# Spreading half of the last query tile's top-k selection over the sparse-attention loop on the Vector engine

A Trainium2 kernel in raw Bass, reviewed for correctness before it was run.

## The reference

~~~python
import jax, jax.numpy as jnp
from jax import lax
import numpy as np
import math
D_MODEL = 1024
BATCH = 1
SEQ = 1024
DEPTH = 2
N_HEADS = D_MODEL // 128
QK_NOPE_DIM = 64
QK_ROPE_DIM = 32
QK_HEAD_DIM = QK_NOPE_DIM + QK_ROPE_DIM
V_HEAD_DIM = 64
ATTN_WIDTH = N_HEADS * V_HEAD_DIM
Q_LORA_RANK = D_MODEL // 4
KV_LORA_RANK = D_MODEL // 4
ROPE_THETA = 10000.0
Q_BLOCK = 128
FOURIER_WIDTH = D_MODEL // 2
FOURIER_GROUP_DIM = 128
N_FOURIER_GROUPS = FOURIER_WIDTH // FOURIER_GROUP_DIM
N_BRANCHES = 2
NORM_EPS = 1e-6
IN_WIDTH = (Q_LORA_RANK + KV_LORA_RANK + QK_ROPE_DIM + ATTN_WIDTH
            + 2 * FOURIER_WIDTH + N_BRANCHES * D_MODEL)
def _rms_norm(x, g):
    xf = x.astype(jnp.float32)
    y = xf * lax.rsqrt(jnp.mean(xf * xf, axis=-1, keepdims=True) + NORM_EPS)
    return (y * g.astype(jnp.float32)).astype(x.dtype)
def _rope_tables(seq_len, dtype):
    half = QK_ROPE_DIM // 2
    inv_freq = ROPE_THETA ** (-jnp.arange(half, dtype=jnp.float32) / half)
    pos = jnp.arange(seq_len, dtype=jnp.float32)
    ang = pos[:, None] * inv_freq[None, :]
    return jnp.cos(ang).astype(dtype), jnp.sin(ang).astype(dtype)
def _apply_rope(x, cos, sin):
    half = QK_ROPE_DIM // 2
    x1, x2 = x[..., :half], x[..., half:]
    c, s = cos[:, None, :], sin[:, None, :]
    return jnp.concatenate([x1 * c - x2 * s, x2 * c + x1 * s], axis=-1)
def _split_in(p):
    sizes = [Q_LORA_RANK, KV_LORA_RANK, QK_ROPE_DIM, ATTN_WIDTH,
             FOURIER_WIDTH, FOURIER_WIDTH, D_MODEL]
    idx = []
    acc = 0
    for s in sizes:
        acc += s
        idx.append(acc)
    return jnp.split(p, idx, axis=-1)
def _bidirectional_attention(q, k, v):
    b, h, s, dk = q.shape
    nb = s // Q_BLOCK
    scale = QK_HEAD_DIM ** -0.5
    qb = q.reshape(b, h, nb, Q_BLOCK, dk).transpose(2, 0, 1, 3, 4)
    def one_block(q_blk):
        sc = jnp.einsum('bhqd,bhkd->bhqk', q_blk, k).astype(jnp.float32) * scale
        p = jax.nn.softmax(sc, axis=-1)
        return jnp.einsum('bhqk,bhkd->bhqd', p.astype(v.dtype), v)
    o = lax.map(one_block, qb)
    return o.transpose(1, 2, 0, 3, 4).reshape(b, h, s, V_HEAD_DIM)
def _mla_branch(c_q, c_kv, k_pe, q_latent_g, kv_latent_g, w_uq, w_ukv,
                q_head_g, k_head_g, cos, sin):
    b, s, _ = c_q.shape
    q = (_rms_norm(c_q, q_latent_g) @ w_uq).reshape(b, s, N_HEADS, QK_HEAD_DIM)
    kv = (_rms_norm(c_kv, kv_latent_g) @ w_ukv).reshape(b, s, N_HEADS, QK_NOPE_DIM + V_HEAD_DIM)
    k_nope, v = kv[..., :QK_NOPE_DIM], kv[..., QK_NOPE_DIM:]
    k_pe_h = jnp.broadcast_to(k_pe[:, :, None, :], (b, s, N_HEADS, QK_ROPE_DIM))
    k = jnp.concatenate([k_nope, k_pe_h], axis=-1)
    q = _rms_norm(q, q_head_g)
    k = _rms_norm(k, k_head_g)
    q = jnp.concatenate([q[..., :QK_NOPE_DIM], _apply_rope(q[..., QK_NOPE_DIM:], cos, sin)], axis=-1)
    k = jnp.concatenate([k[..., :QK_NOPE_DIM], _apply_rope(k[..., QK_NOPE_DIM:], cos, sin)], axis=-1)
    o = _bidirectional_attention(q.transpose(0, 2, 1, 3), k.transpose(0, 2, 1, 3),
                                 v.transpose(0, 2, 1, 3))
    return o.transpose(0, 2, 1, 3).reshape(b, s, ATTN_WIDTH)
def _fourier_branch(u):
    b, s, _ = u.shape
    ug = u.astype(jnp.float32).reshape(b, s, N_FOURIER_GROUPS, FOURIER_GROUP_DIM)
    f = jnp.real(jnp.fft.fft2(ug, axes=(1, 3), norm='ortho'))
    return f.reshape(b, s, FOURIER_WIDTH).astype(u.dtype)
def first_inputs(seed: int = 0) -> dict:
    key = jax.random.key(seed)
    ks = jax.random.split(key, 14)
    L, D = DEPTH, D_MODEL
    def nrm(k, shape, fan_in):
        return jax.random.normal(k, shape, jnp.float32) * fan_in ** -0.5
    def gain(k, shape):
        return 1.0 + 0.05 * jax.random.normal(k, shape, jnp.float32)
    return {
        "x": jax.random.normal(ks[0], (BATCH, SEQ, D), jnp.float32),
        "norm_g": gain(ks[1], (L, D)),
        "w_in": nrm(ks[2], (L, D, IN_WIDTH), D),
        "q_latent_g": gain(ks[3], (L, Q_LORA_RANK)),
        "kv_latent_g": gain(ks[4], (L, KV_LORA_RANK)),
        "w_uq": nrm(ks[5], (L, Q_LORA_RANK, N_HEADS * QK_HEAD_DIM), Q_LORA_RANK),
        "w_ukv": nrm(ks[6], (L, KV_LORA_RANK, N_HEADS * (QK_NOPE_DIM + V_HEAD_DIM)), KV_LORA_RANK),
        "q_head_g": gain(ks[7], (L, QK_HEAD_DIM)),
        "k_head_g": gain(ks[8], (L, QK_HEAD_DIM)),
        "w_attn_proj": nrm(ks[9], (L, ATTN_WIDTH, D), ATTN_WIDTH),
        "w_fourier_proj": nrm(ks[10], (L, FOURIER_WIDTH, D), FOURIER_WIDTH),
        "b_merge": 0.1 * jax.random.normal(ks[11], (L, N_BRANCHES, D), jnp.float32),
        "w_out": nrm(ks[12], (L, D, D), D) * (2 * DEPTH) ** -0.5,
    }
def first_block(x, norm_g, w_in, q_latent_g, kv_latent_g, w_uq, w_ukv, q_head_g,
              k_head_g, w_attn_proj, w_fourier_proj, b_merge, w_out):
    _, s, _ = x.shape
    cos, sin = _rope_tables(s, x.dtype)
    for l in range(DEPTH):
        h = _rms_norm(x, norm_g[l])
        p = h @ w_in[l]
        c_q, c_kv, k_pe, z_a, u_f, z_f, g_a, g_f = _split_in(p)
        o_a = _mla_branch(c_q, c_kv, k_pe, q_latent_g[l], kv_latent_g[l], w_uq[l], w_ukv[l],
                          q_head_g[l], k_head_g[l], cos, sin)
        y_a = (o_a * jax.nn.silu(z_a)) @ w_attn_proj[l]
        y_f = (_fourier_branch(u_f) * jax.nn.silu(z_f)) @ w_fourier_proj[l]
        m = (jax.nn.sigmoid(g_a + b_merge[l, 0]) * y_a
             + jax.nn.sigmoid(g_f + b_merge[l, 1]) * y_f)
        x = x + m @ w_out[l]
    return x
DEPTH_2 = 1
D_MIX = D_MODEL
ATT_HEADS = 8
ATT_HEAD_DIM = 64
ATT_WIDTH = ATT_HEADS * ATT_HEAD_DIM
KV_LATENT = 128
IDX_HEADS = 8
IDX_DIM = 32
TOPK_MAX = 256
SSM_WIDTH = D_MIX - ATT_WIDTH
GROUP_CH = 16
N_GROUPS = SSM_WIDTH // GROUP_CH
STATE = 64
DT_MIN = 0.001
DT_MAX = 0.1
LN_EPS = 1e-5
RMS_EPS = 1e-6
DEEPNORM_ALPHA = (2 * DEPTH_2) ** 0.25
DEEPNORM_BETA = (8 * DEPTH_2) ** -0.25
SPLITS = (ATT_WIDTH, KV_LATENT, IDX_HEADS * IDX_DIM, IDX_DIM, IDX_HEADS, ATT_WIDTH, SSM_WIDTH, SSM_WIDTH)
D_IN = sum(SPLITS)
def _split_points():
    pts, acc = [], 0
    for s in SPLITS[:-1]:
        acc += s
        pts.append(acc)
    return pts
def layer_norm(x, g, b):
    xf = x.astype(jnp.float32)
    mu = jnp.mean(xf, axis=-1, keepdims=True)
    var = jnp.mean(jnp.square(xf - mu), axis=-1, keepdims=True)
    y = (xf - mu) * lax.rsqrt(var + LN_EPS) * g.astype(jnp.float32) + b.astype(jnp.float32)
    return y.astype(x.dtype)
def rms_norm(x, g):
    xf = x.astype(jnp.float32)
    y = xf * lax.rsqrt(jnp.mean(jnp.square(xf), axis=-1, keepdims=True) + RMS_EPS)
    return y * g.astype(jnp.float32)
def dsa_attention(q, c_kv, q_idx, k_idx, w_idx, kv_g, w_uk, w_uv):
    bsz, seq, _ = q.shape
    n_sel = min(TOPK_MAX, seq // 4)
    n_blk = seq // Q_BLOCK
    c = rms_norm(c_kv, kv_g)
    qh = q.reshape(bsz, seq, ATT_HEADS, ATT_HEAD_DIM)
    q_lat = jnp.einsum('bshd,hcd->bshc', qh, w_uk).astype(jnp.float32) * (ATT_HEAD_DIM ** -0.5)
    qi = q_idx.reshape(bsz, seq, IDX_HEADS, IDX_DIM).astype(jnp.float32) * (IDX_DIM ** -0.5)
    ki = k_idx.astype(jnp.float32)
    wi = w_idx.astype(jnp.float32) * (IDX_HEADS ** -0.5)
    key_pos = jnp.arange(seq, dtype=jnp.int32)
    neg = jnp.finfo(jnp.float32).min
    def to_blocks(a):
        return jnp.moveaxis(a.reshape(bsz, n_blk, Q_BLOCK, *a.shape[2:]), 1, 0)
    def block(args):
        blk, ql_b, qi_b, wi_b = args
        q_pos = blk * Q_BLOCK + jnp.arange(Q_BLOCK, dtype=jnp.int32)
        causal = key_pos[None, :] <= q_pos[:, None]
        idx_logits = jnp.einsum('bthd,bsd->bths', qi_b, ki)
        index_score = jnp.einsum('bths,bth->bts', jax.nn.relu(idx_logits), wi_b)
        index_score = jnp.where(causal[None], index_score, neg)
        _, sel = lax.top_k(index_score, n_sel)
        valid = sel <= q_pos[None, :, None]
        c_sel = jax.vmap(lambda cb, ib: cb[ib])(c, sel)
        s = jnp.einsum('bthc,btkc->bthk', ql_b, c_sel)
        s = jnp.where(valid[:, :, None, :], s, neg)
        p = jax.nn.softmax(s, axis=-1)
        return jnp.einsum('bthk,btkc->bthc', p, c_sel)
    o_lat = lax.map(block, (jnp.arange(n_blk, dtype=jnp.int32), to_blocks(q_lat), to_blocks(qi), to_blocks(wi)))
    o_lat = jnp.moveaxis(o_lat, 0, 1).reshape(bsz, seq, ATT_HEADS, KV_LATENT)
    out = jnp.einsum('bshc,hcd->bshd', o_lat.astype(w_uv.dtype), w_uv)
    return out.reshape(bsz, seq, ATT_WIDTH).astype(q.dtype)
def _ssm_combine(e_i, e_j):
    a_i, b_i = e_i
    a_j, b_j = e_j
    return a_j * a_i, a_j * b_i + b_j
def s5_branch(u, log_dt, a_re, a_im, b_re, b_im, c_re, c_im, d_skip, w_glu, b_glu):
    bsz, seq, _ = u.shape
    f32 = jnp.float32
    u32 = u.astype(f32).reshape(bsz, seq, N_GROUPS, GROUP_CH)
    lam = lax.complex(a_re.astype(f32), a_im.astype(f32))
    dt = jnp.exp(log_dt.astype(f32))[:, None]
    a_bar = jnp.exp(lam * dt)
    b_bar = ((a_bar - 1.0) / lam)[..., None] * lax.complex(b_re.astype(f32), b_im.astype(f32))
    c_mat = lax.complex(c_re.astype(f32), c_im.astype(f32))
    bu = jnp.einsum('bsgc,gpc->bsgp', u32.astype(jnp.complex64), b_bar)
    a_seq = jnp.broadcast_to(a_bar[None, None], (1, seq, N_GROUPS, STATE))
    _, states = lax.associative_scan(_ssm_combine, (a_seq, bu), axis=1)
    y = jnp.einsum('bsgp,gcp->bsgc', states, c_mat).real + d_skip.astype(f32) * u32
    y = jax.nn.gelu(y.reshape(bsz, seq, SSM_WIDTH))
    h = jnp.einsum('bsc,ce->bse', y, w_glu.astype(f32)) + b_glu.astype(f32)
    val, gate = jnp.split(h, 2, axis=-1)
    return (val * jax.nn.sigmoid(gate)).astype(u.dtype)
def hybrid_layer(x, w_in, kv_g, w_uk, w_uv, log_dt, a_re, a_im, b_re, b_im, c_re, c_im, d_skip, w_glu, b_glu, w_out, ln_g, ln_b):
    proj = jnp.einsum('bsd,de->bse', x, w_in)
    q, c_kv, q_idx, k_idx, w_idx, gate_a, u, gate_s = jnp.split(proj, _split_points(), axis=-1)
    att = dsa_attention(q, c_kv, q_idx, k_idx, w_idx, kv_g, w_uk, w_uv)
    ssm = s5_branch(u, log_dt, a_re, a_im, b_re, b_im, c_re, c_im, d_skip, w_glu, b_glu)
    mixed = jnp.concatenate([att * jax.nn.silu(gate_a), ssm * jax.nn.silu(gate_s)], axis=-1)
    y = jnp.einsum('bse,ed->bsd', mixed, w_out)
    return layer_norm(DEEPNORM_ALPHA * x + y, ln_g, ln_b)
def second_inputs(seed: int = 0) -> dict:
    key = jax.random.key(seed)
    ks = jax.random.split(key, 19)
    f = jnp.float32
    L = DEPTH_2
    nrm = jax.random.normal
    x = nrm(ks[0], (BATCH, SEQ, D_MODEL), f)
    w_in = nrm(ks[1], (L, D_MODEL, D_IN), f) * (D_MODEL ** -0.5)
    kv_norm_g = 1.0 + 0.1 * nrm(ks[2], (L, KV_LATENT), f)
    w_uk = nrm(ks[3], (L, ATT_HEADS, KV_LATENT, ATT_HEAD_DIM), f) * (KV_LATENT ** -0.5)
    w_uv = nrm(ks[4], (L, ATT_HEADS, KV_LATENT, ATT_HEAD_DIM), f) * (KV_LATENT ** -0.5) * DEEPNORM_BETA
    log_dt = jax.random.uniform(ks[5], (L, N_GROUPS), f, minval=math.log(DT_MIN), maxval=math.log(DT_MAX))
    n = jnp.arange(STATE, dtype=f)
    a_re = -0.5 + 0.01 * nrm(ks[6], (L, N_GROUPS, STATE), f)
    a_im = jnp.pi * n + 0.01 * nrm(ks[7], (L, N_GROUPS, STATE), f)
    b_re = nrm(ks[8], (L, N_GROUPS, STATE, GROUP_CH), f) * ((2 * GROUP_CH) ** -0.5)
    b_im = nrm(ks[9], (L, N_GROUPS, STATE, GROUP_CH), f) * ((2 * GROUP_CH) ** -0.5)
    c_re = nrm(ks[10], (L, N_GROUPS, GROUP_CH, STATE), f) * ((2 * STATE) ** -0.5)
    c_im = nrm(ks[11], (L, N_GROUPS, GROUP_CH, STATE), f) * ((2 * STATE) ** -0.5)
    d_skip = nrm(ks[12], (L, N_GROUPS, GROUP_CH), f)
    w_glu = nrm(ks[13], (L, SSM_WIDTH, 2 * SSM_WIDTH), f) * (SSM_WIDTH ** -0.5)
    b_glu = 0.01 * nrm(ks[14], (L, 2 * SSM_WIDTH), f)
    w_out = nrm(ks[15], (L, D_MIX, D_MODEL), f) * (D_MIX ** -0.5) * DEEPNORM_BETA
    ln_g = 1.0 + 0.1 * nrm(ks[16], (L, D_MODEL), f)
    ln_b = 0.01 * nrm(ks[17], (L, D_MODEL), f)
    return {'x': x, 'w_in': w_in, 'kv_norm_g': kv_norm_g, 'w_uk': w_uk, 'w_uv': w_uv,
            'log_dt': log_dt, 'a_re': a_re, 'a_im': a_im, 'b_re': b_re, 'b_im': b_im,
            'c_re': c_re, 'c_im': c_im, 'd_skip': d_skip, 'w_glu': w_glu, 'b_glu': b_glu,
            'w_out': w_out, 'ln_g': ln_g, 'ln_b': ln_b}
def second_block(x, w_in, kv_norm_g, w_uk, w_uv, log_dt, a_re, a_im, b_re, b_im, c_re, c_im, d_skip, w_glu, b_glu, w_out, ln_g, ln_b):
    h = x
    for l in range(DEPTH_2):
        h = hybrid_layer(h, w_in[l], kv_norm_g[l], w_uk[l], w_uv[l], log_dt[l], a_re[l], a_im[l],
                         b_re[l], b_im[l], c_re[l], c_im[l], d_skip[l], w_glu[l], b_glu[l],
                         w_out[l], ln_g[l], ln_b[l])
    return h
def setup_inputs(seed=0):
    out = dict(first_inputs(seed))
    for name, value in second_inputs(seed + 1).items():
        if name != "x":
            out[name + "_2"] = value
    return out
def reference(
    x, norm_g, w_in, q_latent_g, kv_latent_g, w_uq, w_ukv, q_head_g, k_head_g, w_attn_proj,
    w_fourier_proj, b_merge, w_out, w_in_2, kv_norm_g_2, w_uk_2, w_uv_2, log_dt_2, a_re_2,
    a_im_2, b_re_2, b_im_2, c_re_2, c_im_2, d_skip_2, w_glu_2, b_glu_2, w_out_2, ln_g_2, ln_b_2,
):
    x = first_block(
        x, norm_g, w_in, q_latent_g, kv_latent_g, w_uq, w_ukv, q_head_g, k_head_g, w_attn_proj,
        w_fourier_proj, b_merge, w_out,
    )
    return second_block(
        x, w_in_2, kv_norm_g_2, w_uk_2, w_uv_2, log_dt_2, a_re_2, a_im_2, b_re_2, b_im_2,
        c_re_2, c_im_2, d_skip_2, w_glu_2, b_glu_2, w_out_2, ln_g_2, ln_b_2,
    )
_drawn_inputs = setup_inputs
def setup_inputs(seed=0):
    import zlib
    import numpy as np
    out = dict(_drawn_inputs(seed))
    spreads = {}
    factors = {'norm_g': 4.479,
     'q_latent_g': 8.0,
     'kv_latent_g': 8.0,
     'w_uq': 3.597,
     'w_ukv': 3.25,
     'q_head_g': 8.0,
     'k_head_g': 8.0,
     'w_attn_proj': 3.245,
     'b_merge': 8.0,
     'kv_norm_g_2': 8.0,
     'w_uk_2': 3.288,
     'w_uv_2': 2.678,
     'log_dt_2': 64.0,
     'a_re_2': 64.0,
     'a_im_2': 64.0,
     'b_re_2': 64.0,
     'b_im_2': 64.0,
     'c_re_2': 64.0,
     'c_im_2': 64.0,
     'b_glu_2': 64.0,
     'ln_b_2': 5.699}
    for name, (base, spread) in spreads.items():
        noise = np.random.default_rng([zlib.crc32(name.encode()), seed]).standard_normal(out[name].shape)
        drawn = base * np.exp(spread * noise) if base else spread * noise
        out[name] = __import__('jax').numpy.asarray(drawn.astype(out[name].dtype))
    for name, factor in factors.items():
        out[name] = (out[name] * factor).astype(out[name].dtype)
    return out
~~~

## The kernel before

This version passed the check below.

Parts that the change does not touch are left out, as marked.

~~~python
from contextlib import ExitStack
import numpy as np
import concourse.bass as bass
from concourse import mybir
ALU = mybir.AluOpType
ACT = mybir.ActivationFunctionType
AX = mybir.AxisListType
F32 = mybir.dt.float32
F32R = mybir.dt.float32r
P = 128
S = 1024
D = 1024
NT = S // P
KD = D // P
L = 2
H = 8
QL = KVL = 256
NOPE, ROPE, VD = 64, 32, 64
QK = NOPE + ROPE
HR = ROPE // 2
AW = H * VD
FW = 512
FG = FW // P
HF = S // 2 + 1
EPS = 1e-6
C_PE, C_ZA, C_U, C_ZF = 512, 544, 1056, 1568
C_GA, C_GF = 2080, 3104
H_ACT = 6
N_SPLIT = 8 + 2 * KD
UNITS = H * NT
N_ROWS = KD + 4 + 2 * KD
ROUND = [1 + 2 * NT, 2 * NT, 8, NT, 4 * NT, NT + 1, 9, NT, 8, 8, 8 * KD, 2 * NT]
FIXED = [UNITS // 2, 0, UNITS // 2, 0, UNITS, UNITS, H, 4 * H]
BANK_USES = [sum((n + 7 - b) // 8 for n in ROUND) + FIXED[b] for b in range(8)]
CHUNKS = [(3, "c"), (1, "u"), (2, "up"), (1, "dft"), (1, "za"), (1, "zf")]
CHUNKS += [(4, f"gate{m}") for m in range(KD)] + [(1, "out0"), (1, "out1")]
W_SLOTS = 2
C_COLS = QL + KVL + ROPE
W_DMAS = [sum(n for n, _ in CHUNKS[s::W_SLOTS]) for s in range(W_SLOTS)]
W_TAKES = [sum(n > 0 for n, _ in CHUNKS[s::W_SLOTS]) for s in range(W_SLOTS)]
KVC = 128
IH, ID = 8, 32
TOPK = 256
CH, NG, NST = 16, 32, 64
SW = CH * NG
CL = 8
NC = S // CL
NPAIR = NG // 2
HP = NPAIR // 4
ALPHA = 2 ** 0.25
LN_EPS = 1e-5
MASKED = -3.0e38
TAKEN = -3.4e38
C2_C, C2_GA, C2_U, C2_GS = 512, 936, 1448, 1960
NIDX = C2_GA - C2_C
S5_LOADS = 4 + 2
CHUNKS2 = ["idx", "u", "ga", "gs", "glu", "q", "out0", "out1"]
class Banks:
    def __init__(self, full, free):
        self.full, self.free = full, free
        self.n = [1] * 8
        self.layer = None
    def enter(self, layer):
        self.layer, self.start = layer, list(self.n)
    def leave(self, layers):
        assert [n - s for n, s in zip(self.n, self.start)] == BANK_USES, (self.n, self.start, BANK_USES)
        self.layer = None
        self.n = [s + layers * u for s, u in zip(self.start, BANK_USES)]
    def count(self, b):
        return self.n[b] if self.layer is None else self.layer * BANK_USES[b] + self.n[b]
    def take(self, b):
        self.n[b] += 1
        return self.count(b) - 1 if self.layer is None else self.layer * BANK_USES[b] + (self.n[b] - 1)
    def skip(self, n):
        for i in range(n):
            self.n[i % 8] += 1
class Steps:
    def __init__(self, eng, sem):
        self.eng, self.sem, self.n, self.layer, self.per = eng, sem, 0, None, 0
    def enter(self, layer, per):
        self.layer, self.per, self.start = layer, per, self.n
    def leave(self, layers):
        assert self.n - self.start == self.per, (self.n - self.start, self.per)
        self.layer, self.n = None, self.start + layers * self.per
    def done(self, ins):
        ins.then_inc(self.sem, 1)
        self.n += 1
    def wait(self):
        self.eng.wait_ge(self.sem, self.n if self.layer is None else self.layer * self.per + self.n)
    def link(self, ins):
        self.done(ins)
        self.wait()
def build(nc, a, out, dbg=None):
    with ExitStack() as ctx:
        def sb(name, shape, dt=F32):
            return ctx.enter_context(nc.sbuf_tensor(name, shape, dt))
        def sb2(name, rounded, shape):
            with nc.sbuf_tensor(name, shape, F32) as plain:
                pass
            return plain, sb(rounded, shape, F32R)
        def sem(name):
            return ctx.enter_context(nc.semaphore(name))
        PS = ctx.enter_context(nc.psum_tensor("PS", [P, 8, 512], F32))
        hT, hHi = sb2("hT", "hHi", [P, KD, S])
        R0, uHi = sb2("R0", "uHi", [P, 8, 1024])
        R1, hLo = sb2("R1", "hLo", [P, 8, 1024])
        R2a, R2aR = sb2("R2a", "R2aR", [P, 4, 1024])
        R2b = sb("R2b", [P, 4, 1024])
        R3a, R3aR = sb2("R3a", "R3aR", [P, 4, 1024])
        R3b, R3bR = sb2("R3b", "R3bR", [P, 4, 1024])
        W, WR = sb2("W", "WR", [P, W_SLOTS, KD * C_COLS])
        ident = sb("ident", [P, P])
        dft_d = sb("dft_d", [P, 2 * P])
        u_mid = sb("u_mid", [P, FG, P])
        cosT = sb("cosT", [P, NT, HR])
        sinT = sb("sinT", [P, NT, HR])
        eps = sb("eps", [P, 1])
        rows = sb("rows", [P, P])
        pT = sb("pT", [P, N_ROWS])
        gq = sb("gq", [P, QK])
        gk = sb("gk", [P, QK])
        ssx = sb("ssx", [P, NT])
        rsx = sb("rsx", [P, NT])
        ssc = sb("ssc", [P, 2 * NT])
        ssh = sb("ssh", [P, 2, NT, H])
        rsh = sb("rsh", [P, 2, NT, H])
        kpe = sb("kpe", [P, NT, ROPE])
        kro = sb("kro", [P, NT, ROPE])
        rt = sb("rt", [P, 4, NT, HR])
        rtp = sb("rtp", [P, 4, NT, HR])
        negm = sb("negm", [P, UNITS])
        rsum = sb("rsum", [P, UNITS])
        rinv = sb("rinv", [P, UNITS])
        mark = sb("mark", [P, 1])
        epsl = sb("epsl", [P, 1])
        x1 = R1
        xn = [R2a[:, t, :] if t < 4 else R2b[:, t - 4, :] for t in range(NT)]
        c_tok = R2a[:, :, :].rearrange("p a b -> p (a b)").rearrange("p (t c) -> p t c", t=NT)
        cT = R2b
        uT = R3a
        fold = R3b[:, :, :].rearrange("p a b -> p (a b)").rearrange("p (g e s) -> p g e s", g=FG, e=2)
        V = R3a[:, :, :].rearrange("p a b -> p (a b)").rearrange("p (j c) -> p j c", j=NT)
        fT = R3b
        odd = R2a[:, 0:2, :].rearrange("p a b -> p (a b)").rearrange("p (g s) -> p g s", g=FG)
        v_mid = R2a[0:1, 2, 0:512]
        r0 = R0[:, :, :].rearrange("p a b -> p (a b)")
        r1 = R1[:, :, :].rearrange("p a b -> p (a b)")
        q_tok = r0[:, 0:NT * H * QK].rearrange("p (t c) -> p t c", t=NT)
        stage = r0[:, NT * H * QK:NT * H * QK + 2 * NT * QK].rearrange("p (s t c) -> p s t c", s=2, t=NT)
        tmp = r0[:, NT * H * QK:NT * H * QK + 1024].rearrange("p (i c) -> p i c", i=2)
        k_tok = r1[:, 0:4096].rearrange("p (t h c) -> p t h c", t=NT, h=H)
        v_tok = r1[:, 4096:8192].rearrange("p (t h c) -> p t h c", t=NT, h=H)
        r2a = R2a[:, :, :].rearrange("p a b -> p (a b)")
        o_tok = r2a.rearrange("p (t c) -> p t c", t=NT)
        Pb = [R2b[:, 0, :], R2b[:, 1, :]]
        PT = [R2b[:, 2, :], R2b[:, 3, :]]
        qkT = [[R3aR[:, i, :], R3aR[:, 2 + i, :]] for i in range(2)]
        qk_lo = WR[:, 1, 0:4096].rearrange("p (i s) -> p i s", i=4)
        qkT_lo = [[qk_lo[:, i, :], qk_lo[:, 2 + i, :]] for i in range(2)]
        oT = R2b
        mT = R0
        hTmp = [R3aR[:, 2 * (k % 2), :] if k < 4 else R3aR[:, k - 4, :] for k in range(KD)]
        uwHi = [R3bR[:, 2 * i, :].rearrange("p (k c) -> p k c", k=8) for i in range(2)]
        uwLo = [R3bR[:, 2 * i + 1, :].rearrange("p (k c) -> p k c", k=8) for i in range(2)]
        wHi = [R2aR[:, 2 * i, :].rearrange("p (k c) -> p k c", k=8) for i in range(2)]
        wLo = [R2aR[:, 2 * i + 1, :].rearrange("p (k c) -> p k c", k=8) for i in range(2)]
        sg = R3a[:, :, :].rearrange("p a b -> p (a b)").rearrange("p (i c) -> p i c", c=512)
        def flat(t):
            return t[:, :, :].rearrange("p a b -> p (a b)")
        r3a, r3b, r2b, hTf = flat(R3a), flat(R3b), flat(R2b), flat(hT)
        xT = hT
        sel, at = [], 0
        for t in range(NT):
            w = (t + 1) * P
            half, lo = (r2a, at) if t < 7 else (r2b, 0)
            sel.append(half[:, lo:lo + w])
            at += w
        c2 = r2b[:, 1024:2048].rearrange("p (t c) -> p t c", t=NT)
        c2T = r2b[:, 2048:3072]
        kiz = r0[:, 0:4096].rearrange("p (i s) -> p i s", i=4)
        qiT = r3a[:, 0:2048].rearrange("p (m s) -> p m s", m=2)
        rl = [r3a[:, 2048:3072], r3a[:, 3072:4096]]
        wtok = ssh[:, 0, :, :]
        m8 = ssc[:, 0:8]
        U = r0[:, 0:4096].rearrange("p (j c) -> p j c", j=CL)
        U4 = r0[:, 0:4096].rearrange("p (g j c) -> p g j c", g=NG, j=CL)
        Y = U
        UT = r0[:, 4096:8192].rearrange("p (g c) -> p g c", g=NG)
        yT = r0[:, 4096:8192].rearrange("p (k s) -> p k s", k=4)
        prow = r3b[:, 3328:3712].rearrange("p (i c) -> p i c", i=3)
        lrow = r3b[0:NPAIR, 3712:3714]
        drow = r3b[0:NG, 3716:3716 + CH]
        craw = r3b[:, 0:1024].rearrange("p (i c) -> p i c", i=8)
        lam = r3b[:, 1024:1072].rearrange("p (i q) -> p i q", i=3)
        scr = r3b[:, 1088:1088 + 40 * NPAIR].rearrange("p (i q) -> p i q", i=40)
        CT = flat(u_mid).rearrange("p (i q c) -> p i q c", i=2, q=NPAIR)
        Bb = rt[:, :, :, :].rearrange("p a b c -> p (a b c)").rearrange("p (i q c) -> p i q c", i=2, q=NPAIR)
        Braw = r3b[:, 1728:2240].rearrange("p (i q c) -> p i q c", i=2, q=NPAIR)
        s5c = gk[:, 0:3 * NPAIR].rearrange("p (i q) -> p i q", i=3)
        apow = kpe[:, :, :].rearrange("p a b -> p (a b)").rearrange("p (i q j) -> p i q j", i=2, q=NPAIR)
        def part(t, lo, f, n=1024):
            return t[:, lo + n * (f % 2):lo + n * (f % 2) + n]
        G = [part(r3b, 0, f).rearrange("p (i q j c) -> p i q j c", i=2, q=HP, j=CL) for f in range(2)]
        st_ = [part(r3b, 0, f).rearrange("p (i q c) -> p i q c", i=2, q=HP) for f in range(2)]
        M1 = [part(r3b, 2048, f).rearrange("p (i q c) -> p i q c", i=2, q=HP) for f in range(2)]
        X = M1
        K16 = [part(r3a, 0, f)[0:CH].rearrange("p (g c) -> p g c", g=2 * HP) for f in range(2)]
        rot = [part(r3a, 0, f).rearrange("p (i q c) -> p i q c", i=2, q=HP) for f in range(2)]
        TT = [part(r3a, 2048, f).rearrange("p (g c) -> p g c", g=2 * HP) for f in range(2)]
        ca_re = [part(r2b, 3072, f, 512).rearrange("p (q i c) -> p q i c", q=HP, i=CL) for f in range(2)]
        ca_ni = [x.rearrange("p (q i c) -> p q i c", q=HP, i=CL) for x in
                 (r2a[:, 3584:4096], rtp[:, :, :, :].rearrange("p a b c -> p (a b c)"))]
        mix = R1
        DT = rinv[0:CH, 0:NG]
        dtmp = kro[0:CH, 0:2 * HP, 0:CH]
        vb = [r3b[:, 0:512], r3b[:, 512:1024]]
        gb = [r3b[:, 1024:1536], r3b[:, 1536:2048]]
# ... lines 218 to 231 left out
        xres = nc.dram_tensor("xres", (S, D), F32, kind="Internal").ap()
# ... lines 233 to 998 left out
        def _(act):
            bk = Banks(full, free)
            st = Steps(act, s_act)
            PER = NT + 2 * NT
# ... lines 1003 to 1313 left out
        def _(dve):
            bk = Banks(full, free)
            st = Steps(dve, s_dve)
            PER = 1 + NT + NT + 4 + 2 * NT + 9 + H
# ... lines 1318 to 1554 left out
            ROUNDER = 1.5 * 2.0 ** 23
# ... lines 1556 to 1570 left out
                tt(dst, p, v("eki"), ALU.mult)
            def sincos(sn, cs, z):
                n, rr, x2, p, q, m, b0, b1 = (v(i) for i in ("sn", "sr", "sx", "sp", "sq", "sm", "sb0", "sb1"))
                ts(n, z, 0.6366197723675814, ROUNDER, ALU.mult, ALU.add)
                ts(n, n, -ROUNDER, None, ALU.add)
                rest = np.pi / 2
                cur = z
                for bits in (9, 20, 31):
                    part_ = float(np.floor(rest * 2.0 ** bits) / 2.0 ** bits)
                    stt(rr, n, -part_, cur, ALU.mult, ALU.add)
                    rest -= part_
                    cur = rr
                stt(rr, n, -float(rest), rr, ALU.mult, ALU.add)
                tt(x2, rr, rr, ALU.mult)
                ts(p, x2, 1 / 362880.0, -1 / 5040.0, ALU.mult, ALU.add)
                for c in (1 / 120.0, -1 / 6.0):
                    tt(p, p, x2, ALU.mult)
                    ts(p, p, c, None, ALU.add)
                tt(p, p, x2, ALU.mult)
                tt(p, p, rr, ALU.mult)
                tt(p, p, rr, ALU.add)
                ts(q, x2, -1 / 3628800.0, 1 / 40320.0, ALU.mult, ALU.add)
                for c in (-1 / 720.0, 1 / 24.0, -0.5):
                    tt(q, q, x2, ALU.mult)
                    ts(q, q, c, None, ALU.add)
                tt(q, q, x2, ALU.mult)
                ts(q, q, 1.0, None, ALU.add)
                for src, half, bit in ((n, m, b0), (m, x2, b1)):
                    ts(half, src, 0.5, -0.25, ALU.mult, ALU.add)
                    ts(half, half, ROUNDER, None, ALU.add)
                    ts(half, half, -ROUNDER, None, ALU.add)
                    stt(bit, half, -2.0, src, ALU.mult, ALU.add)
                ts(n, b0, -1.0, 1.0, ALU.mult, ALU.add)
                ts(b1, b1, -2.0, 1.0, ALU.mult, ALU.add)
                ts(m, b0, -2.0, 1.0, ALU.mult, ALU.add)
                tt(m, m, b1, ALU.mult)
                tt(x2, p, n, ALU.mult)
                tt(rr, q, b0, ALU.mult)
                tt(x2, x2, rr, ALU.add)
                tt(sn, x2, b1, ALU.mult)
                tt(x2, q, n, ALU.mult)
                tt(rr, p, b0, ALU.mult)
                tt(x2, x2, rr, ALU.add)
                tt(cs, x2, m, ALU.mult)
            dt_, zr, zi = v("dt"), v("zr"), v("zi")
            exp(dt_, lam[:, 0, :])
            tt(zr, lam[:, 1, :], dt_, ALU.mult)
            tt(zi, lam[:, 2, :], dt_, ALU.mult)
            er, sn, cs = v("size"), v("sine"), v("cosine")
            exp(er, zr)
            sincos(sn, cs, zi)
            tt(apow[:, 0, :, 0], er, cs, ALU.mult)
            tt(apow[:, 1, :, 0], er, sn, ALU.mult)
            m1, m2 = v("m1"), v("m2")
            for n0 in (1, 2, 4):
                for j in range(n0):
                    ar, ai = apow[:, 0, :, n0 - 1], apow[:, 1, :, n0 - 1]
                    br, bi = apow[:, 0, :, j], apow[:, 1, :, j]
                    tt(m1, ar, br, ALU.mult)
                    tt(m2, ai, bi, ALU.mult)
                    tt(apow[:, 0, :, n0 + j], m1, m2, ALU.subtract)
                    tt(m1, ar, bi, ALU.mult)
                    tt(m2, ai, br, ALU.mult)
                    tt(apow[:, 1, :, n0 + j], m1, m2, ALU.add)
            for _ in range(3):
                tt(er, er, er, ALU.mult)
                tt(m1, cs, cs, ALU.mult)
                tt(m2, sn, sn, ALU.mult)
                tt(sn, sn, cs, ALU.mult)
                ts(sn, sn, 2.0, None, ALU.mult)
                tt(cs, m1, m2, ALU.subtract)
            for i, x in enumerate((er, cs, sn)):
                st.link(dve.tensor_copy(s5c[:, i, :], x))
            lr, li = lam[:, 1, :], lam[:, 2, :]
            tt(m1, lr, lr, ALU.mult)
            tt(m2, li, li, ALU.mult)
            tt(m1, m1, m2, ALU.add)
            inv, fr, fi, am = v("inv"), v("fr"), v("fi"), v("am")
            st.link(dve.reciprocal(inv, m1))
            ts(am, apow[:, 0, :, 0], -1.0, None, ALU.add)
            ai = apow[:, 1, :, 0]
            tt(m1, am, lr, ALU.mult)
            tt(m2, ai, li, ALU.mult)
            tt(fr, m1, m2, ALU.add)
            tt(fr, fr, inv, ALU.mult)
            tt(m1, ai, lr, ALU.mult)
            tt(m2, am, li, ALU.mult)
            tt(fi, m1, m2, ALU.subtract)
            tt(fi, fi, inv, ALU.mult)
            def wide(x):
                return x.unsqueeze(2).broadcast_to([P, NPAIR, CH])
            tt(Bb[:, 0], Braw[:, 0], wide(fr), ALU.mult)
            tt(Bb[:, 1], Braw[:, 0], wide(fi), ALU.mult)
            tt(Braw[:, 0], Braw[:, 1], wide(fi), ALU.mult)
            tt(Bb[:, 0], Bb[:, 0], Braw[:, 0], ALU.subtract)
            tt(Braw[:, 1], Braw[:, 1], wide(fr), ALU.mult)
            dve.tensor_tensor(Bb[:, 1], Bb[:, 1], Braw[:, 1], ALU.add).then_inc(s2_prep, 1)
            for i in range(6):
                bk.take(i)
            dve.wait_ge(s2_rows, 16 * 7)
            for t in range(NT):
                b = (6 + t) % 8
                bk.take(b)
                dve.wait_ge(free[b], bk.count(b))
                st.link(dve.reciprocal(ssx[:, t:t + 1], ssx[:, t:t + 1]))
                dve.scalar_tensor_tensor(out=c2[:, t, :], in0=c2[:, t, :], scalar=ssx[:, t:t + 1], in1=kvg,
                                         op0=ALU.mult, op1=ALU.mult).then_inc(s2_c, 1)
            for b in (7, 0):
                bk.take(b)
            st.done(dve.memset(sel[1][:, 0:P], 0.0))
            st.done(dve.tensor_copy(sel[1][:, P:2 * P], tri[:, :]))
            st.done(dve.tensor_copy(sel[0], tri[:, :]))
            for i in range((NT - 2) * IH):
                t, h = 2 + i // IH, i % IH
                b = 2 * (i % 4)
                bk.take(b)
                dve.wait_ge(free[b], bk.count(b))
                src, w = rl[i % 2][:, 0:(t + 1) * P], wtok[:, t, h:h + 1]
                if h == 0:
                    dve.tensor_scalar(sel[t], src, w, None, ALU.mult).then_inc(s2_acc, 1)
                else:
                    dve.wait_ge(s2_acc, i)
                    dve.scalar_tensor_tensor(out=sel[t], in0=src, scalar=w, in1=sel[t], op0=ALU.mult, op1=ALU.add
                                             ).then_inc(s2_acc, 1)
                if h == IH - 1:
                    dve.wait_ge(s2_acc, i + 1)
                    diag = sel[t][:, t * P:(t + 1) * P]
                    st.done(dve.tensor_tensor(diag, diag, tri[:, :], ALU.add))
            st.wait()
            def select(t, part=range(TOPK // 8)):
                for _ in part:
                    st.link(dve.max(m8, sel[t]))
                    st.link(dve.match_replace(sel[t], m8, sel[t], TAKEN))
                if TOPK // 8 - 1 not in part:
                    return
                ts(sel[t], sel[t], TAKEN, MASKED, ALU.is_gt, ALU.mult)
            def scan(f):
                p = f % 2
                dve.wait_ge(s2_w, f + 1)
                for i in range(2):
                    for q in range(HP):
                        qq = f * HP + q
                        if (i, q) == (1, HP - 1):
                            st.wait()
                        z = dve.tensor_tensor_scan(st_[p][:, i, q, :], s5c[:, 0, qq:qq + 1].broadcast_to([P, NC]),
                                                   M1[p][:, i, q, :], 0.0, ALU.mult, ALU.add)
                        if (i, q) == (1, HP - 1):
                            z.then_inc(s2_z, 1)
                        else:
                            st.done(z)
            select(2)
            select(3)
            scan(0)
            scan(1)
            select(4)
            select(5, range(0, 16))
            scan(2)
            scan(3)
            select(5, range(16, TOPK // 8))
            select(6)
            select(7)
            bk.n = list(marks["attention"])
            dve.wait_ge(s2_glu, 8)
            dve.wait_ge(s2_ln, 32)
            def att_norm(t):
                dve.wait_ge(free[2], sums2[t])
                st.link(dve.reciprocal(rinv[:, H * t:H * t + H], rsum[:, H * t:H * t + H]))
                o = arrive(7)
                dve.tensor_tensor(att[t % 2].rearrange("p (h d) -> p h d", h=H), o.rearrange("p (h d) -> p h d", h=H),
                                  rinv[:, H * t:H * t + H].unsqueeze(2).broadcast_to([P, H, VD]), ALU.mult
                                  ).then_inc(free[7], 1)
            def att_gate(t):
                o = arrive(6)
                m = mix[:, 0:4, t * P:(t + 1) * P]
                dve.tensor_tensor(m, m, o.rearrange("p (k c) -> p k c", k=4), ALU.mult).then_inc(free[6], 1)
            def residual(t, n):
                x = xt[t % 2]
                if n == 1:
                    dve.wait_ge(s2_xt[t % 2], 16 * (t // 2 + 1))
                o = arrive(6 + n)
                xx = x[:, n * 512:(n + 1) * 512]
                dve.scalar_tensor_tensor(out=xx, in0=xx, scalar=ALPHA, in1=o, op0=ALU.mult, op1=ALU.add
                                         ).then_inc(free[6 + n], 1)
                if n == 1:
                    half_free[t] = bk.count(7)
                    return
                dve.wait_ge(free[7], half_free[t])
                dve.wait_ge(free[6], bk.count(6))
                st.link(dve.tensor_reduce(ssc[:, t:t + 1], x, AX.X, ALU.add))
                ts(ssc[:, t:t + 1], ssc[:, t:t + 1], -1.0 / D, None, ALU.mult)
                dve.tensor_scalar(x, x, ssc[:, t:t + 1], None, ALU.add).then_inc(s2_r, 1)
            half_free = {}
            def layer_norm(t):
                x = xt[t % 2]
                dve.wait_ge(s2_sq, t + 1)
                st.link(dve.reciprocal(rsx[:, t:t + 1], rsx[:, t:t + 1]))
                stt(x, x, rsx[:, t:t + 1], lng, ALU.mult, ALU.mult)
                dve.tensor_tensor(x, x, lnb, ALU.add).then_inc(s2_o, 1)
            def turned(u):
                t, h = u // H, u % H
                n = min(4, t + 1)
                o = arrive(4)
                if t >= 4:
                    bk.take(5)
                dve.tensor_copy(PT2[h // 4][:, 0:n, (h % 4) * P:(h % 4 + 1) * P],
                                o[:, 0:n * P].rearrange("p (k c) -> p k c", k=n)).then_inc(free[4], 1)
            sums2 = {}
            for u in range(H * NT):
                t, h = u // H, u % H
                b = 2 * (u % 2)
                arrive(b)
                w = (t + 1) * P
                if h == H - 1:
                    sums2[t] = bk.count(b)
                if u >= 2:
                    bp = 2 * (u % 2)
                    dve.wait_ge(full[4 + (((u - 2) // H) >= 4)], bk.count(4 + (((u - 2) // H) >= 4)))
                dve.tensor_tensor_reduce(Pb2[u % 2][:, 0:w], PS[:, b:b + 2, :].rearrange("p a c -> p (a c)")[:, 0:w],
                                         sel[t], -1.0, 3.4e38, ALU.add, ALU.min, negm[:, u:u + 1]).then_inc(s2_nm, 1)
                if u >= 1:
                    turned(u - 1)
                if h == 5:
                    bk.take(6)
                if t >= 2:
                    if h == 0:
                        residual(t - 2, 0)
                    if h == 4:
                        layer_norm(t - 2)
                if t >= 1:
                    if h == 1:
                        bk.take(6)
                    if h == 2:
                        att_norm(t - 1)
                    if h == 3:
                        att_gate(t - 1)
                    if h == 6:
                        residual(t - 1, 1)
            turned(H * NT - 1)
            residual(NT - 2, 0)
            bk.take(6)
            att_norm(NT - 1)
            att_gate(NT - 1)
            layer_norm(NT - 2)
            residual(NT - 1, 1)
            residual(NT - 1, 0)
            layer_norm(NT - 1)
        @block.gpsimd
        def _(pool):
            bk = Banks(full, free)
            st = Steps(pool, s_pool)
            q3 = q_tok.rearrange("p t (h c) -> p t h c", h=H)
            pool.wait_ge(s_const, 64)
            with pool.Fori(0, L) as l:
                bk.enter(l)
                st.enter(l, 9 * H)
                for n in ROUND[:7]:
                    bk.skip(n)
                pool.wait_ge(s_hrs, l + 1)
                qs, ks = stage[:, 0], stage[:, 1]
                x1p, x2p = qs[:, :, NOPE:NOPE + HR], qs[:, :, NOPE + HR:QK]
                def over(gain, n):
                    return gain.unsqueeze(1).broadcast_to([P, NT, n])
                for h in range(H):
                    rq = rsh[:, 0, :, h:h + 1]
                    rk = rsh[:, 1, :, h:h + 1]
                    if h >= 1:
                        pool.wait_ge(full[7], bk.count(7) - 2)
                    st.link(pool.tensor_tensor(qs, q3[:, :, h, :], rq.broadcast_to([P, NT, QK]), ALU.mult))
                    st.link(pool.tensor_tensor(qs, qs, over(gq[:, :], QK), ALU.mult))
                    st.done(pool.tensor_tensor(rtp[:, 0], x1p, cosT[:, :, :], ALU.mult))
                    st.done(pool.tensor_tensor(rtp[:, 1], x2p, sinT[:, :, :], ALU.mult))
                    st.done(pool.tensor_tensor(rtp[:, 2], x2p, cosT[:, :, :], ALU.mult))
                    st.link(pool.tensor_tensor(rtp[:, 3], x1p, sinT[:, :, :], ALU.mult))
                    st.link(pool.tensor_tensor(x1p, rtp[:, 0], rtp[:, 1], ALU.subtract))
                    pool.tensor_tensor(x2p, rtp[:, 2], rtp[:, 3], ALU.add).then_inc(s_stage, 1)
                    if h >= 1:
                        pool.wait_ge(full[7], bk.count(7))
                    st.link(pool.tensor_tensor(ks[:, :, 0:NOPE], k_tok[:, :, h, :],
                                               rk.broadcast_to([P, NT, NOPE]), ALU.mult))
                    st.link(pool.tensor_tensor(ks[:, :, 0:NOPE], ks[:, :, 0:NOPE], over(gk[:, 0:NOPE], NOPE),
                                               ALU.mult))
                    pool.tensor_tensor(ks[:, :, NOPE:QK], kro[:, :, :], rk.broadcast_to([P, NT, ROPE]), ALU.mult
                                       ).then_inc(s_stage, 1)
                    for _ in range(4):
                        bk.take(7)
                for k in range(H_ACT, KD):
                    pool.wait_ge(s_hlo, l * KD + k + 1)
                    pool.tensor_tensor(hHi[:, k, :], hT[:, k, :], hLo[:, k, :].bitcast(F32), ALU.subtract
                                       ).then_inc(s_hin[1], 1)
                for b, n in enumerate(FIXED):
                    if b != 7:
                        bk.n[b] += n
                for n in ROUND[7:]:
                    bk.skip(n)
            bk.leave(L)
            st.leave(L)
            pool.wait_ge(s_xnew, L + 1)
            pool.memset(kiz, 0.0).then_inc(s2_kz, 1)
            pool.wait_ge(s2_prep, 1)
            def mul(o, x, y):
                st.done(pool.tensor_tensor(o, x, y, ALU.mult))
            def add(o, x, y, op=ALU.add):
                return pool.tensor_tensor(o, x, y, op)
            def prep(f):
                p = f % 2
                if f == 0:
                    pool.wait_ge(free[7], marks["C"][0])
                    pool.wait_ge(free[0], marks["C"][1])
                if f >= 2:
                    pool.wait_ge(full[7], marks["y", f - 2])
                qs = slice(f * HP, (f + 1) * HP)
                g = [G[p][:, i] for i in range(2)]
                tmp0 = ca_re[p]
                tmp1 = ca_ni[p]
                b4 = [Bb[:, i, qs, :].unsqueeze(2).broadcast_to([P, HP, CL, CH]) for i in range(2)]
                a4 = [apow[:, i, qs, :].unsqueeze(3).broadcast_to([P, HP, CL, CH]) for i in range(2)]
                b3 = [Bb[:, i, qs, :].unsqueeze(2).broadcast_to([P, HP, CL - 1, CH]) for i in range(2)]
                r3 = [apow[:, i, qs, CL - 2::-1].unsqueeze(3).broadcast_to([P, HP, CL - 1, CH]) for i in range(2)]
                lo = slice(0, CL - 1)
                mul(g[0][:, :, lo], b3[0], r3[0])
                mul(tmp0[:, :, lo], b3[1], r3[1])
                mul(g[1][:, :, lo], b3[0], r3[1])
                mul(tmp1[:, :, lo], b3[1], r3[0])
                st.done(pool.tensor_copy(g[0][:, :, CL - 1], Bb[:, 0, qs, :]))
                st.done(pool.tensor_copy(g[1][:, :, CL - 1], Bb[:, 1, qs, :]))
                st.wait()
                st.link(add(g[0][:, :, lo], g[0][:, :, lo], tmp0[:, :, lo], ALU.subtract))
                add(g[1][:, :, lo], g[1][:, :, lo], tmp1[:, :, lo]).then_inc(s2_G, 1)
                pool.wait_ge(s2_G, f + 1)
                c4 = [CT[:, i, qs, :].unsqueeze(2).broadcast_to([P, HP, CL, CH]) for i in range(2)]
                s4 = part(r3b, 2048, f)[:, 0:512].rearrange("p (q i c) -> p q i c", q=HP, i=CL)
                mul(ca_re[p], c4[0], a4[0])
                mul(s4, c4[1], a4[1])
                mul(ca_ni[p], c4[1], a4[0])
                st.wait()
                st.link(add(ca_re[p], ca_re[p], s4))
                mul(s4, c4[0], a4[1])
                st.wait()
                add(ca_ni[p], ca_ni[p], s4, ALU.subtract).then_inc(s2_CA, 1)
            def skip(f):
                p = f % 2
                if f >= 1:
                    pool.wait_ge(s2_K, f)
                pool.wait_ge(free[3], marks["kernel", f])
                gs = slice(2 * HP * f, 2 * HP * (f + 1))
                st.link(pool.tensor_tensor(dtmp, ident[0:CH, 0:CH].unsqueeze(1).broadcast_to([CH, 2 * HP, CH]),
                                           DT[:, gs].unsqueeze(2).broadcast_to([CH, 2 * HP, CH]), ALU.mult))
                add(K16[p][:, :, 0:CH], K16[p][:, :, 0:CH], dtmp).then_inc(s2_K, 1)
            def rotations(f):
                for p in range(2):
                    pool.wait_ge(s2_TT[p], 16 * CL * (f // 2 + 1))
                R, T = (x[:, 0:2048].rearrange("p (f i q c) -> p f i q c", f=2, i=2, q=HP) for x in (r3a, r3b))
                R0_, R1_, W0, W1 = R[:, :, 0], R[:, :, 1], T[:, :, 0], T[:, :, 1]
                def first(i):
                    return s5c[:, i, f * HP:(f + 2) * HP].rearrange("p (f q) -> p f q", f=2).unsqueeze(3)
                st.done(pool.memset(R0_[:, :, :, 0:1], 1.0))
                st.done(pool.memset(R1_[:, :, :, 0:1], 0.0))
                st.done(pool.tensor_copy(R0_[:, :, :, 1:2], first(1)))
                st.done(pool.tensor_copy(R1_[:, :, :, 1:2], first(2)))
                st.wait()
                n = 2
                while n < NC:
                    hr, hi = R0_[:, :, :, n // 2:n // 2 + 1], R1_[:, :, :, n // 2:n // 2 + 1]
                    dr, di = R0_[:, :, :, n:n + 1], R1_[:, :, :, n:n + 1]
                    t0, t1 = W0[:, :, :, 0:1], W0[:, :, :, 1:2]
                    mul(t0, hr, hr)
                    mul(t1, hi, hi)
                    mul(di, hr, hi)
                    st.wait()
                    st.done(add(dr, t0, t1, ALU.subtract))
                    st.link(add(di, di, di))
                    m = n - 1
                    br = dr.broadcast_to([P, 2, HP, m])
                    bi = di.broadcast_to([P, 2, HP, m])
                    cr, ci = R0_[:, :, :, 1:n], R1_[:, :, :, 1:n]
                    er_, ei_ = R0_[:, :, :, n + 1:2 * n], R1_[:, :, :, n + 1:2 * n]
                    w0, w1 = W0[:, :, :, 0:m], W1[:, :, :, 0:m]
                    mul(er_, cr, br)
                    mul(w0, ci, bi)
                    mul(ei_, cr, bi)
                    mul(w1, ci, br)
                    st.wait()
# ... lines 1953 to 1956 left out
            def rotate(f):
                p = f % 2
                R = rot[p]
# ... lines 1960 to 2028 left out
def kernel(**inputs):
# ... lines 2030 to 2033 left out
    for name, v in {**inputs, **tables()}.items():
        v = np.ascontiguousarray(v)
        arrays[f"in_{name}"] = v
        a[name] = nc.dram_tensor(f"in_{name}", v.shape, mybir.dt.from_np(v.dtype), kind="ExternalInput").ap()
    out = nc.dram_tensor("out_0", (1, S, D), F32, kind="ExternalOutput").ap()
# ... lines 2039 to 2042 left out
~~~

## The change

The 32 rounds of `max` and `match_replace` for query tile 7 all ran before the attention loop, although that mask is not needed until `t == 7`. The change leaves the first 16 rounds there and puts the other 16 in single steps of the loop, at the `(t, h)` pairs listed in `LATE`. The pairs avoid h = 0, 2 and 4, where the Vector engine already has `residual(t - 2, 0)`, `att_norm` or `layer_norm` work. Attention should start earlier, with the remaining rounds filling Vector idle time.

~~~diff
--- before.py
+++ after.py
@@ -53,8 +53,9 @@
 TAKEN = -3.4e38
 C2_C, C2_GA, C2_U, C2_GS = 512, 936, 1448, 1960
 NIDX = C2_GA - C2_C
 S5_LOADS = 4 + 2
+LATE = [(3, 7)] + [(t, h) for t in (4, 5, 6) for h in (1, 3, 5, 6, 7)]
 CHUNKS2 = ["idx", "u", "ga", "gs", "glu", "q", "out0", "out1"]
 class Banks:
     def __init__(self, full, free):
         self.full, self.free = full, free
@@ -1727,9 +1728,9 @@
             scan(2)
             scan(3)
             select(5, range(16, TOPK // 8))
             select(6)
-            select(7)
+            select(7, range(0, TOPK // 8 - len(LATE)))
             bk.n = list(marks["attention"])
             dve.wait_ge(s2_glu, 8)
             dve.wait_ge(s2_ln, 32)
             def att_norm(t):
@@ -1788,8 +1789,11 @@
                 dve.tensor_tensor_reduce(Pb2[u % 2][:, 0:w], PS[:, b:b + 2, :].rearrange("p a c -> p (a c)")[:, 0:w],
                                          sel[t], -1.0, 3.4e38, ALU.add, ALU.min, negm[:, u:u + 1]).then_inc(s2_nm, 1)
                 if u >= 1:
                     turned(u - 1)
+                if (t, h) in LATE:
+                    i = TOPK // 8 - len(LATE) + LATE.index((t, h))
+                    select(7, range(i, i + 1))
                 if h == 5:
                     bk.take(6)
                 if t >= 2:
                     if h == 0:
~~~

## The check

The check is the build for the chip, then a run in the instruction-level simulator with its race detector on. The run must end, and the outputs must be finite and agree with the reference within bounds. The ways it can end:

A. it passes
B. a data race: two accesses to the same memory (SBUF, PSUM or DRAM) that nothing orders, a PSUM bank conflict among them
C. a semaphore race: a wait that different increments can meet, or an increment or clear that is not ordered with a wait and can change what the wait sees
D. deadlock or hang: instructions wait on each other for ever, whether the build finds the cycle, the simulator stops, or the run times out
E. NaN or inf turns up in an output or on the way
F. wrong values: finite, but they differ from the reference by more than the check allows
G. a read of memory that was never written or still holds another tile's data, or an access out of bounds
H. the build refuses the kernel: no space, an operand or instruction that the hardware rules do not allow, or a check of the builder such as low-precision accumulation
I. the chip stops the program with an error

## The review, before the run

**Round count.** `LATE` has 1 + 3·5 = 16 entries, so the early call is `select(7, range(0, 16))`. It returns before the closing `ts`, because 31 is not in that range. The late indices run from 16 at (3,7) to 31 at (6,7). Only the last contains `TOPK // 8 - 1`, so the threshold `ts` runs once, at u = 55. The first reader of `sel[7]` is the `tensor_tensor_reduce` at u = 56. `ts` is used as a linked step throughout `sincos`, so the mask is complete and waited for. Safe.

**`sel[7]`.** It is `r2b[:, 0:1024]`. The old version needed those bytes intact until t = 7, so no other engine can be writing them in the loop. Tiles t < 7 read their own `sel[t]` in `r2a`. `c2` and `c2T` start at column 1024. Safe.

**Semaphores and banks.** `select` takes no bank and waits only on `s_dve` through `Steps`. The number of links is unchanged, only moved. No new cross-engine wait appears, so no cycle is added. Safe.

**Values.** Each late round runs `max` and then `match_replace`, both linked, with no other Vector work between them. `residual` likewise runs its reduce, scale and add together. In program order neither sees the other's scratch, and the selected set is the same. No new read of unwritten memory, shape or instruction form appears.

**The scratch `m8`.** `m8 = ssc[:, 0:8]`. In the loop `residual(t, 0)` uses `ssc[:, t:t + 1]` for the row mean, so every column 0..7 overlaps `m8`. Previously all selection finished before the first `residual`; now they alternate. Three directions need an order:

- `match_replace` reading `m8`, then `tensor_reduce` writing `ssc[:, t]`: closed by `st.link`.
- `ts` writing `ssc[:, t]`, then `max` writing `m8`: closed by the link in `ts`.
- `dve.tensor_scalar(x, x, ssc[:, t:t + 1], None, ALU.add).then_inc(s2_r, 1)` reading the column, then `max` writing it. This reader increments `s2_r`, not `s_dve`. `st.wait()` does not count it, and the Vector engine never waits on `s2_r` in the code shown.

A visible way back is `dve.wait_ge(s2_sq, t + 1)` in `layer_norm`, by way of ScalarE.

**Trips.**

- (3,7): `layer_norm(1)` at (3,4) has already closed the chain for `residual(1, 0)`. Safe.
- (4,0): `residual(2, 0)` ends with the `tensor_scalar` that reads `ssc[:, 2]`.
- (4,1): `select` issues `dve.max(m8, ...)`, which writes `ssc[:, 0:8]`. Since the read, the engine has waited for the scores of u = 33, for `full[4]` of u = 31 and, in `turned(32)`, for the transposes of u = 32. These need the exponent of u = 32, which needs `s2_nm`, not `s2_r`.
- `layer_norm(2)` waits only at (4,4). (5,1) and (6,1) have the same doubt.
- h = 5, 6, 7 come after `layer_norm` and are ordered.

An order at (4,1) would exist only if ScalarE squared tile 2 before the exponent of u = 32. That part is not shown, and it would stall ScalarE behind `residual`.

**Does a same-engine write after read count?** The existing code treats it as if it does. In `skip`, `pool.wait_ge(s2_K, f)` is the Pool engine waiting on its own earlier `add`, and what it protects is `dtmp`. In `prep`, `pool.wait_ge(s2_G, f + 1)` protects `tmp1`, which is `ca_ni[p]`, from the next `mul`. The last `scan` step also calls `st.wait()` before its `s2_z` signal, so in-order completion is not assumed. The Trainium skill's VectorE page also says the drain between Vector operations does not by itself order same-engine accesses; it measured the read-after-write case.

**Least trust:** `m8` sharing `ssc` with `residual`, first at (4,1). The main way this passes is a detector that accepts program order for write-after-read on one in-order engine.

Chances: A 0.27, B 0.66, C 0.01, D 0.01, E 0.01, F 0.02, G 0.01, H 0.01, I 0.00.

Forecast: B

## The result

The version failed with a data race.

~~~text
RaceCondition: Single-core race (core 0)
WRITE(ssc) without proper synchronization with prior op READ(ssc) which is DVE instruction #1675, but this WRITE is only synchronized with DVE instructions through #1674.
Prior Instruction I-13481 : DVE TensorScalarPtr wait:S[dve_steps]>=696 out=[dt.float32@R3b_set+2048:[[4096, 128], [1, 1024]]] in=[dt.float32@R3b_set+2048:[[4096, 128], [1, 1024]], dt.float32@ssc_set+2:[[16, 128], [1, 1]]] op0=AluOpType.add reverse0=False op1=AluOpType.bypass reverse1=False apply_transpose=False is_tensor_scalar_addr=False is_scalar_tensor_tensor=False is_tensor_tensor_scan=False negate_second_output=False  update:S[centred_ready]++1
Current Instruction I-13487 : DVE Max out=[dt.float32@ssc_set:[[16, 128], [1, 8]]] in=[dt.float32@R2b_set:[[4096, 128], [1, 1024]]]  update:S[dve_steps]++1
~~~

## The repair

A later version passed the same check. Against the failing version:

~~~diff
--- before.py
+++ after.py
@@ -49,19 +49,18 @@
 HP = NPAIR // 4
 ALPHA = 2 ** 0.25
 LN_EPS = 1e-5
 MASKED = -3.0e38
 TAKEN = -3.4e38
 C2_C, C2_GA, C2_U, C2_GS = 512, 936, 1448, 1960
 NIDX = C2_GA - C2_C
 S5_LOADS = 4 + 2
 LATE = [(3, 7)] + [(t, h) for t in (4, 5, 6) for h in (1, 3, 5, 6, 7)]
-CHUNKS2 = ["idx", "u", "ga", "gs", "glu", "q", "out0", "out1"]
 class Banks:
     def __init__(self, full, free):
         self.full, self.free = full, free
         self.n = [1] * 8
         self.layer = None
     def enter(self, layer):
         self.layer, self.start = layer, list(self.n)
     def leave(self, layers):
         assert [n - s for n, s in zip(self.n, self.start)] == BANK_USES, (self.n, self.start, BANK_USES)
@@ -1751,21 +1750,21 @@
                 o = arrive(6 + n)
                 xx = x[:, n * 512:(n + 1) * 512]
                 dve.scalar_tensor_tensor(out=xx, in0=xx, scalar=ALPHA, in1=o, op0=ALU.mult, op1=ALU.add
                                          ).then_inc(free[6 + n], 1)
                 if n == 1:
                     half_free[t] = bk.count(7)
                     return
                 dve.wait_ge(free[7], half_free[t])
                 dve.wait_ge(free[6], bk.count(6))
-                st.link(dve.tensor_reduce(ssc[:, t:t + 1], x, AX.X, ALU.add))
-                ts(ssc[:, t:t + 1], ssc[:, t:t + 1], -1.0 / D, None, ALU.mult)
-                dve.tensor_scalar(x, x, ssc[:, t:t + 1], None, ALU.add).then_inc(s2_r, 1)
+                st.link(dve.tensor_reduce(ssc[:, NT + t:NT + t + 1], x, AX.X, ALU.add))
+                ts(ssc[:, NT + t:NT + t + 1], ssc[:, NT + t:NT + t + 1], -1.0 / D, None, ALU.mult)
+                dve.tensor_scalar(x, x, ssc[:, NT + t:NT + t + 1], None, ALU.add).then_inc(s2_r, 1)
             half_free = {}
             def layer_norm(t):
                 x = xt[t % 2]
                 dve.wait_ge(s2_sq, t + 1)
                 st.link(dve.reciprocal(rsx[:, t:t + 1], rsx[:, t:t + 1]))
                 stt(x, x, rsx[:, t:t + 1], lng, ALU.mult, ALU.mult)
                 dve.tensor_tensor(x, x, lnb, ALU.add).then_inc(s2_o, 1)
             def turned(u):
                 t, h = u // H, u % H
~~~

## Which parts matter

Each of these was run through the same check:

- only the part of the repair at lines 58 to 58 (from `CHUNKS2 = ["idx", "u", "ga", "gs", "glu", "q", "out0", "out1"]`) of the failing version: failed with a data race, as before
- only the part of the repair at lines 1760 to 1762 (from `st.link(dve.tensor_reduce(ssc[:, t:t + 1], x, AX.X, ALU.add))`) of the failing version: passed the check

## Why

**The fault.** The change moves 16 rounds of `select(7, ...)` into the attention loop. Each round writes its eight maxima to `m8 = ssc[:, 0:8]`. In the same loop `residual(t, 0)` keeps the row mean of tile t in `ssc[:, t:t + 1]`, inside those eight columns. Before the change every selection had finished before the first `residual`, so the shared scratch did no harm.

**The unordered pair.** `residual` ends with `dve.tensor_scalar(x, x, ssc[:, t:t + 1], None, ALU.add).then_inc(s2_r, 1)`. That instruction reads the column and signals only `s2_r`. The next `dve.max(m8, ...)` writes the column. `Steps.wait` counts `s_dve` alone, and from (4,0) to (4,1) no linked step comes between the two.

**The message, counted out.**

- The earlier operation is a `TensorScalarPtr` that reads `ssc_set+2` and updates `centred_ready`. Column 2 means `residual(2, 0)`, called when `t - 2 = 2` and `h == 0`, so at (4,0), u = 32.
- Its `wait:S[dve_steps]>=696` is the wait left by the link of the `ts` before it.
- The later operation is a `Max` that writes eight columns from `ssc_set` and reads 1024 columns at the start of `R2b_set`, which is `sel[7]`. The first entry of `LATE` after (4,0) is (4,1), u = 33.
- The instruction names are six apart, I-13481 and I-13487. Between the two the loop has a `tensor_tensor_reduce`, the `tensor_copy` of `turned(32)` and their waits, which fits.
- "only synchronized with DVE instructions through #1674" says that the Vector engine's known progress stops one short of #1675, the read itself.

The `dve.wait_ge(s2_sq, t + 1)` that could bring the order back through another engine is in `layer_norm(2)`, called only at (4,4). The earlier late round, (3,7), follows `layer_norm(1)` at (3,4) and drew no report.

**The repair.** The three lines in `residual` now use `ssc[:, NT + t:NT + t + 1]`. With `NT` = 8 these are columns 8 to 15. `ssc` is `[P, 2 * NT]`, so they are in bounds and disjoint from `m8`. The two scratches no longer share bytes, so no order is needed. This cures the hazard; it does not merely hide it. The three lines alone passed the check.

Deleting `CHUNKS2 = [...]` has nothing to do with the fault: alone it failed with a data race as before.

**Not settled.** The message gives one pair only. The rounds at (5,1) and (6,1) stand in the same relation to a `residual` whose `layer_norm` has not yet run, but nothing reports them separately. Those at (4,3), (5,3) and (6,3) also precede that `layer_norm`, but come after the linked steps of an earlier round and of `att_norm`; the message does not show whether those would cover the read. Restricting `LATE` to heads after `layer_norm`, or adding a wait before the late `max`, might also pass; not run.

## On a chip

Harm on a chip is not shown and looks unlikely for the reported pair. The Trainium skill's VectorE page measures stale results for a read directly after a write with no semaphore, cured by one intervening Vector operation; it does not measure a write after a read, and here the code puts a `tensor_tensor_reduce` and a `tensor_copy` between the two. The finding therefore rests on the race detector, which does not take program order on the Vector engine as synchronisation.

## The review in hindsight

The review forecast B and named the cause, the buffer and the trip. The deciding step was to list three directions of conflict on `ssc` and test each for a semaphore: "This reader increments `s2_r`, not `s_dve`. `st.wait()` does not count it". It then walked the trips, cleared (3,7) because `layer_norm(1)` precedes it, and named (4,1) as the first pair in doubt. That is the pair in the message, column 2 read and then overwritten by `max`.

It also looked in the existing code for evidence on whether a same-engine write after a read would count. The Pool engine waits on its own `s2_K` and `s2_G` before it reuses `dtmp` and `tmp1`. The run agrees with that reading.

It left open whether ScalarE might have closed the order before (4,1), since that part is not shown, and gave passing 0.27, mainly for a detector that might accept program order. Both doubts were stated as such. No real flaw shows up against the result.

## What to carry to other kernels

When work is moved into a loop, list its small scratch buffers as well as its main operands, and look for aliases that were safe only because the two phases never interleaved. For each alias check write after read too: an instruction that signals some other semaphore is not counted by the engine's own step counter, so a wait on that counter may not cover it, even on the same engine. If there are spare columns that nothing else uses in that phase, giving each user its own removes this conflict, as it did here.
